# A change to a kernel

A Trainium2 kernel in Tile. Each change is traced through the code before it is run; then its result is given, and at the end why.

## The inputs

From the reference program:

~~~python
D_MODEL = 1024
BATCH = 1
SEQ = 256
DEPTH = 2
GRID_W = 64
CTX_LEN = 256
D_FF = 2816
N_MOD = 9
N_BRANCH = 3
FOURIER_GROUPS = 4
FOURIER_CH = 64
RET_HEADS = 6
RET_QK = 32
RET_V = 64
RET_CHUNK = 128
DIFF_HEADS = 6
DIFF_QK = 32
DIFF_V = 64
Q_BLOCK = 128
ROPE_BASE = 10000.0
EPS = 1e-6
F_W = FOURIER_GROUPS * FOURIER_CH
RET_QW = RET_HEADS * RET_QK
RET_VW = RET_HEADS * RET_V
DIFF_QW = DIFF_HEADS * 2 * DIFF_QK
DIFF_VW = DIFF_HEADS * DIFF_V
D_IN = F_W + 2 * RET_QW + 2 * RET_VW + 2 * DIFF_QW + DIFF_VW + N_BRANCH * D_MODEL
kernel_name = "hybrid_fourier_retention_diffattn_dit"
_drawn_inputs = setup_inputs
def setup_inputs(seed: int = 0) -> dict:
    key = jax.random.key(seed)
    ks = jax.random.split(key, 20)
    f32 = jnp.float32
    def nrm(k, shape, scale):
        return jax.random.normal(k, shape, f32) * scale
    base_logit = jnp.log(2.0 ** (5.0 + jnp.arange(RET_HEADS, dtype=f32)) - 1.0)
    return {
        "x": nrm(ks[0], (BATCH, SEQ, D_MODEL), 1.0),
        "c": nrm(ks[1], (BATCH, D_MODEL), 1.0),
        "ctx": nrm(ks[2], (BATCH, CTX_LEN, D_MODEL), 1.0),
        "c_ctx": nrm(ks[3], (D_MODEL,), 1.0),
        "w_ada": nrm(ks[4], (DEPTH, D_MODEL, N_MOD * D_MODEL), 0.5 * D_MODEL ** -0.5),
        "b_ada": nrm(ks[5], (DEPTH, N_MOD * D_MODEL), 0.02),
        "norm_g": 1.0 + nrm(ks[6], (DEPTH, 3, D_MODEL), 0.02),
        "ffn_w1": nrm(ks[7], (DEPTH, 2, D_MODEL, D_FF), D_MODEL ** -0.5),
        "ffn_w3": nrm(ks[8], (DEPTH, 2, D_MODEL, D_FF), D_MODEL ** -0.5),
        "ffn_w2": nrm(ks[9], (DEPTH, 2, D_FF, D_MODEL), D_FF ** -0.5),
        "w_in": nrm(ks[10], (DEPTH, D_MODEL, D_IN), D_MODEL ** -0.5),
        "ret_decay_logit": base_logit + nrm(ks[11], (DEPTH, 2, RET_HEADS), 0.01),
        "diff_lambda": nrm(ks[12], (DEPTH, 4, DIFF_QK), 0.1),
        "diff_subln": 1.0 + nrm(ks[13], (DEPTH, DIFF_V), 0.02),
        "w_branch_f": nrm(ks[14], (DEPTH, F_W, D_MODEL), F_W ** -0.5),
        "w_branch_r": nrm(ks[15], (DEPTH, RET_VW, D_MODEL), RET_VW ** -0.5),
        "w_branch_d": nrm(ks[16], (DEPTH, DIFF_VW, D_MODEL), DIFF_VW ** -0.5),
        "w_out": nrm(ks[17], (DEPTH, D_MODEL, D_MODEL), D_MODEL ** -0.5),
        "final_g": 1.0 + nrm(ks[18], (D_MODEL,), 0.02),
    }
def setup_inputs(seed=0):
    import zlib
    import numpy as np
    out = dict(_drawn_inputs(seed))
    spreads = {}
    factors = {'norm_g': 5.538, 'diff_subln': 26.972, 'final_g': 8.547}
    for name, (base, spread) in spreads.items():
        noise = np.random.default_rng([zlib.crc32(name.encode()), seed]).standard_normal(out[name].shape)
        drawn = base * np.exp(spread * noise) if base else spread * noise
        out[name] = jnp.asarray(drawn.astype(out[name].dtype))
    for name, factor in factors.items():
        out[name] = (out[name] * factor).astype(out[name].dtype)
    return out
~~~

## The kernel

This version passes the check below. Parts that the changes do not touch are left out, as marked.

~~~python
import math
from contextlib import ExitStack
from itertools import zip_longest
import numpy as np
import concourse.bass as bass
import concourse.tile as tile
from concourse import mybir
from concourse._compat import with_exitstack
F32 = mybir.dt.float32
F32R = mybir.dt.float32r
AF = mybir.ActivationFunctionType
ALU = mybir.AluOpType
AX = mybir.AxisListType
P = 128
D = 1024
KD = D // P
L = 256
NTOK = 2 * L
DEPTH = 2
DFF = 2816
KF = DFF // P
NMOD = 9
GRID_W = 64
HEADS = 6
QK = 32
DV = 64
EPS = 1e-6
SCALE = QK ** -0.5
O_F, O_RQ, O_RK, O_RV, O_RG, O_DQ, O_DK, O_DV, O_GT = 0, 256, 448, 640, 1024, 1408, 1792, 2176, 2560
def _constants():
# ... lines 31 to 33 left out
    def swap(half):
        m = np.zeros((P, P), f32)
        for p in range(P):
            m[p ^ half, p] = 1.0
        return m
    out["k_perm"] = np.stack([swap(16), swap(8)], 1)
    def inv(dim):
        return (10000.0 ** (-(np.arange(0, dim, 2, dtype=f32) / f32(dim)).astype(np.float64))).astype(f32)
# ... lines 42 to 56 left out
    for g in range(2):
        s = slice(64 * g, 64 * g + 64)
        cc[s, 0, s] = np.cos(ph)
        cc[s, 1, s] = np.sin(ph)
# ... lines 61 to 67 left out
def dit_kernel(ctx: ExitStack, tc: tile.TileContext, I: dict, out: bass.AP):
    nc = tc.nc
    v, s, te, gp, sy = nc.vector, nc.scalar, nc.tensor, nc.gpsimd, nc.sync
    const = ctx.enter_context(tc.tile_pool(name="const", bufs=1))
    xp = ctx.enter_context(tc.tile_pool(name="xp", bufs=1))
    hp = ctx.enter_context(tc.tile_pool(name="hp", bufs=1))
    wr = ctx.enter_context(tc.tile_pool(name="wr", bufs=4))
    wh = ctx.enter_context(tc.tile_pool(name="wh", bufs=4))
    sm = ctx.enter_context(tc.tile_pool(name="sm", bufs=2))
    ps = ctx.enter_context(tc.tile_pool(name="ps", bufs=2, space=bass.MemoryType.PSUM))
    def psum(name):
        return ps.tile([P, 2, 512], F32, tag="ps", name=name)
    def psum_bg(name):
        return ps.tile([P, 2, 512], F32, tag="psf", name=name)
    def cload(name, shape):
        t = const.tile(shape, F32, name=name)
        sy.dma_start(t, I[name])
        return t
    ident = cload("k_ident", [P, P])
    rows = sm.tile([P, L], F32, tag="h", name="rows")[0:72, 0:P]
# ... lines 88 to 91 left out
    ones = const.tile([P, P], F32, name="ones")
    v.memset(ones, 1.0 / D)
    bones = const.tile([P, P], F32, name="bones")
# ... lines 95 to 97 left out
    ones32 = const.tile([P, 32], F32, name="ones32")
    v.memset(ones32, 1.0)
    eps = const.tile([P, 1], F32, name="eps")
    v.memset(eps, EPS)
    X = [xp.tile([P, KD, NTOK], F32, tag="x", name="xT")]
    dram = ctx.enter_context(tc.tile_pool(name="dram", bufs=1, space=bass.MemoryType.DRAM))
    colT = const.tile([P, 72], F32, name="colT")
    pt = psum("pt_rows")
    te.transpose(pt[:, 0, 0:72], rows[0:72, :], ident[0:72, 0:72])
    v.tensor_copy(colT, pt[:, 0, 0:72])
    cs = const.tile([P, KD, 2], F32, name="cs")
# ... lines 109 to 112 left out
    for l in range(DEPTH):
        modT.append(const.tile([P, NMOD, KD, 2], F32, name=f"modT{l}"))
        biasT.append(const.tile([P, NMOD * KD], F32, name=f"biasT{l}"))
    amod = [const.tile([P, 3, KD, 2], F32, name=f"amod{l}") for l in range(DEPTH)]
    gmod = [const.tile([P, 3, KD, 2], F32, name=f"gmod{l}") for l in range(DEPTH)]
    def load_bias(l):
        br = sm.tile([P, L], F32, tag="h", name=f"brow{l}")[0:72, 0:P]
        sy.dma_start(br, I["b_ada"][l].rearrange("(k p) -> k p", p=P))
        pb = psum_bg(f"pb{l}")
        te.transpose(pb[:, 0, 0:72], br, ident[0:72, 0:72])
        v.tensor_copy(biasT[l], pb[:, 0, 0:72])
    def modulated(l, m):
        if m % 3 == 1:
            n = m // 3
            v.scalar_tensor_tensor(amod[l][:, n], modT[l][:, m], 1.0, ng[:, l, n].unsqueeze(2).to_broadcast([P, KD, 2]),
                                   op0=ALU.add, op1=ALU.mult)
        if m in (2, 5, 8):
            v.tensor_scalar_mul(gmod[l][:, (2, 8, 5).index(m)], modT[l][:, m], 0.5)
    def ada_first(l, hf, pool, c32):
        pa = psum_bg(f"pa{l}")
        for k in range(KD):
            w = wr.tile([P, 2, 512], F32, tag="wr", name="wada")
# ... lines 135 to 140 left out
        mrow = pool.tile([64, 512], F32, tag="mrow", name="mrow")
        v.tensor_copy(mrow, pa[0:64, 0, :])
        for b in range(4):
            te.transpose(pa[:, 1, b * 64:(b + 1) * 64], mrow[:, b * P:(b + 1) * P], ident[0:64, 0:64])
        k4 = slice(4 * hf, 4 * hf + 4)
        v.tensor_tensor(modT[l][:, 0:2, k4],
                        pa[:, 1, 0:256].rearrange("p (b m r) -> p m b r", b=4, m=2)[:, :, :, 0:2],
                        biasT[l][:, 0:16].rearrange("p (m k) -> p m k", m=2)[:, :, k4].unsqueeze(3)
                        .to_broadcast([P, 2, 4, 2]), ALU.add)
        v.scalar_tensor_tensor(amod[l][:, 0, k4], modT[l][:, 1, k4], 1.0,
                               ng[:, l, 0, k4].unsqueeze(2).to_broadcast([P, 4, 2]), op0=ALU.add, op1=ALU.mult)
        yield
    def ada(l, m, pool):
        acc = pool.tile([P, 2, D], F32, tag="aacc", name="aacc")
        for k in range(KD):
            w = wr.tile([P, D], F32, tag="wr", name="wada")
            sy.dma_start(w, I["w_ada"][l, k * P:(k + 1) * P, m * D:(m + 1) * D])
            for t in range(2):
                if k == 0:
                    v.tensor_scalar_mul(acc[:, t], w, cs[:, k, t:t + 1])
                else:
                    v.scalar_tensor_tensor(acc[:, t], w, cs[:, k, t:t + 1], acc[:, t], op0=ALU.mult, op1=ALU.add)
            yield
        pa = psum_bg(f"pa{l}_{m}")
        for q in range(4):
            te.matmul(pa[32 * q:32 * q + 32, 0, :], ones32, acc[:, q % 2, (q // 2) * 512:(q // 2 + 1) * 512],
                      start=True, stop=True, tile_position=(0, 32 * q))
        mrow = pool.tile([P, 512], F32, tag="mrow", name="mrow")
        v.tensor_copy(mrow, pa[:, 0, :])
        for b in range(4):
            te.transpose(pa[:, 1, b * P:(b + 1) * P], mrow[:, b * P:(b + 1) * P], ident)
        v.tensor_tensor(modT[l][:, m].rearrange("p (h b) t -> p h b t", h=2),
                        pa[:, 1, :].rearrange("p (b h t r) -> p h b t r", b=4, h=2, t=2)[:, :, :, :, 0],
                        biasT[l][:, 8 * m:8 * m + 8].rearrange("p (h b) -> p h b", h=2).unsqueeze(3)
                        .to_broadcast([P, 2, 4, 2]), ALU.add)
        modulated(l, m)
        yield
    pending = []
    def background(n):
        while n > 0 and pending:
            try:
                next(pending[0])
                n -= 1
            except StopIteration:
                pending.pop(0)
    def weave(main, fill, share):
        due = 0.0
        live = True
        for _ in main:
            due += share
            while live and due >= 1:
                due -= 1
                live = next(fill, "end") != "end"
        for _ in fill:
            pass
    def split(srcs, nk, n, own=None):
        pool, tag = own or (wh, "w")
        raw = wr.tile([P, nk, n], F32, tag="wr", name="wraw")
        o = 0
        for src in srcs:
            wd = src.shape[-1]
            sy.dma_start(raw[:, :, o:o + wd], src)
            o += wd
        if tag == "v":
            hi, lo = (pool.tile([P, 3, NTOK], F32R, tag=f"v{i}", name=x).rearrange("p a b -> p (a b)")[:, 0:nk * n]
                      .rearrange("p (k n) -> p k n", k=nk) for i, x in enumerate(("whi", "wlo")))
        else:
            hi = pool.tile([P, nk, n], F32R, tag=tag + "hi", name="whi")
            lo = pool.tile([P, nk, n], F32R, tag=tag + "lo", name="wlo")
        split_act(hi, lo, raw)
        return hi, lo
    def rowsof(w, k0, nk, c0, n):
        return w[k0 * P:(k0 + nk) * P, c0:c0 + n].rearrange("(k p) n -> p k n", p=P)
    def mm3(o, wt, k, c0, x, start, stop):
        hi, lo = wt
        xh, xl = x
        a, b = hi[:, k, c0:c0 + P], lo[:, k, c0:c0 + P]
        te.matmul(o, a, xh, start=start, stop=False)
        te.matmul(o, a, xl, start=False, stop=False)
        te.matmul(o, b, xh, start=False, stop=stop)
    def split_act(hi, lo, src):
        s.copy(hi, src)
        v.tensor_tensor(lo, src, hi.bitcast(F32), ALU.subtract)
    def rsqrt(y, t, ms):
        s.activation(y, ms, AF.Abs_reciprocal_sqrt, bias=eps)
        v.tensor_tensor(t, y, y, ALU.mult)
        v.scalar_tensor_tensor(t, ms, EPS, t, op0=ALU.add, op1=ALU.mult)
        v.tensor_scalar(t, t, -0.5, 1.5, op0=ALU.mult, op1=ALU.add)
        v.tensor_tensor(y, y, t, ALU.mult)
    class Stats:
        def __init__(self, name):
            self.name, self.n = name, [0, 0]
            self.acc = sm.tile([P, NTOK], F32, tag="acc", name=f"acc_{name}", bufs=1)
            self.rstd = sm.tile([P, NTOK], F32, tag="rstd", name=f"rstd_{name}", bufs=1)
        def add(self, k, t, close=True):
            c = slice(t * L, (t + 1) * L)
            if self.n[t] == 0:
                s.activation(self.acc[:, c], X[0][:, k, c], AF.Square)
            else:
                sq = sm.tile([P, L], F32, tag="sq", name="sq")
                s.activation(sq, X[0][:, k, c], AF.Square)
                v.tensor_tensor(self.acc[:, c], self.acc[:, c], sq, ALU.add)
            self.n[t] += 1
            if self.n[t] == KD and close:
                self.close(t)
        def close(self, t):
            c = slice(t * L, (t + 1) * L)
            ms = psum(f"ms_{self.name}{t}")[:, 0, 0:L]
            te.matmul(ms, ones, self.acc[:, c], start=True, stop=True)
            tmp = sm.tile([P, L], F32, tag="sq", name="rtmp")
            rsqrt(self.rstd[:, c], tmp, ms)
    def norm_mod(st, l, n, nt, hhi, hlo, ks=range(KD)):
        for t in range(nt // L):
            c = slice(t * L, (t + 1) * L)
            for k in ks:
                h = sm.tile([P, L], F32, tag="h", name="h")
                v.tensor_tensor(h, X[0][:, k, c], st.rstd[:, c], ALU.mult)
                s.activation(h, h, AF.Identity, scale=amod[l][:, n, k, t:t + 1], bias=modT[l][:, 3 * n, k, t:t + 1])
                split_act(hhi[:, k, c], hlo[:, k, c], h)
    def residual(gate, d, t, acc):
        c = slice(t * L, (t + 1) * L)
        v.scalar_tensor_tensor(X[0][:, d, c], acc[:, c], gate[:, d, t:t + 1], X[0][:, d, c],
                               op0=ALU.mult, op1=ALU.add)
    def product(acc, chunks, x, nt, apart=False, outer=False, tiles=2):
        xh, xl = x
        last = chunks[-1][1] + chunks[-1][2] - 1
        for c in ([slice(t * L, (t + 1) * L) for t in range(nt // L)] if apart else [slice(0, nt)]):
            for ms in ([(m,) for m in range(tiles)] if outer else [range(tiles)]):
                for wt, k0, n in chunks:
                    for k in range(n):
                        for m in ms:
                            mm3(acc[:, m, c], wt, k, m * P, (xh[:, k0 + k, c], xl[:, k0 + k, c]),
                                k0 + k == 0, k0 + k == last)
            yield
    def run(gen):
        for _ in gen:
            pass
    def new_h(name):
        return (hp.tile([P, KD, NTOK], F32R, tag="hhi", name=f"hhi_{name}"),
                hp.tile([P, KD, NTOK], F32R, tag="hlo", name=f"hlo_{name}"))
    def load(w, kt, c0, r0=0, pool=None, tags=()):
        return [(split([rowsof(w, r0 + k, min(4, kt - k), c0, 2 * P)], min(4, kt - k), 2 * P,
                       pool and (pool, tags[k // 4])), k, min(4, kt - k))
                for k in range(0, kt, 4)]
    def to_residual(w, kt, x, nt, gate, st, pool, tags, r0=0):
        for cg in range(4):
            acc = psum("py")
            last = st is not None and cg == 3
            if last:
                chunks = load(w, kt, cg * 2 * P, r0, pool, tags)
                for t, _ in enumerate(product(acc, chunks, x, nt, apart=True, outer=True)):
                    for d in range(2):
                        residual(gate, 2 * cg + d, t, acc[:, d])
                        st.add(2 * cg + d, t)
            else:
                for k in range(0, kt, 4):
                    n = min(4, kt - k)
                    wt = split([rowsof(w, r0 + k, n, cg * 2 * P, 2 * P)], n, 2 * P)
                    for i in range(n):
                        for m in range(2):
                            mm3(acc[:, m, 0:nt], wt, i, m * P, (x[0][:, k + i, 0:nt], x[1][:, k + i, 0:nt]),
                                k + i == 0, k + i == kt - 1)
                    yield
                for t in range(nt // L):
                    for d in range(2):
                        residual(gate, 2 * cg + d, t, acc[:, d])
                        if st is not None:
                            st.add(2 * cg + d, t)
    def ffn(l, f, nt, st, mods, rest=None):
        hhi, hlo = new_h(f"f{l}{f}")
        w1, w3, w2 = I["ffn_w1"][l, f], I["ffn_w3"][l, f], I["ffn_w2"][l, f]
        if rest is None:
            first = [load(w, KD, 0) for w in (w1, w3)]
            norm_mod(st, l, 2 * f, nt, hhi, hlo)
            st = Stats(f"f{l}{f}")
        with tc.tile_pool(name=f"ffn{l}{f}", bufs=1) as fp:
            steps = (ada(*m, fp) for m in mods)
            pending[:] = [x for x in steps]
            total = len(mods) * (KD + 1)
            state = [0, 0]
            def tick():
                state[0] += 1
                want = min(total, -(-total * state[0] // 56))
                background(want - state[1])
                state[1] = max(want, state[1])
            for half, (g0, g1) in enumerate(((0, 6), (6, 11))):
                nk = 2 * (g1 - g0)
                ghi = fp.tile([P, 12, NTOK], F32R, tag="ghi", name="ghi")
                glo = fp.tile([P, 12, NTOK], F32R, tag="glo", name="glo")
                for g in range(g0, g1):
                    p1, p3 = psum("p1"), psum_bg("p3")
                    if g == 0 and rest is not None:
                        for k0 in (0, 4):
                            wts = [split([rowsof(w, k0, 4, 0, 2 * P)], 4, 2 * P) for w in (w1, w3)]
                            for _ in zip(rest, range(KD if k0 == 0 else 1)):
                                pass
                            norm_mod(st, l, 2 * f, nt, hhi, hlo, range(k0, k0 + 4))
                            for acc, wt in zip((p1, p3), wts):
                                for k in range(4):
                                    for m in range(2):
                                        mm3(acc[:, m, 0:nt], wt, k, m * P, (hhi[:, k0 + k, 0:nt], hlo[:, k0 + k, 0:nt]),
                                            k0 + k == 0, k0 + k == KD - 1)
                        st = Stats(f"f{l}{f}")
                    elif g == 0:
                        for _ in zip_longest(*[product(acc, c, (hhi, hlo), nt, apart=True) for acc, c in zip((p1, p3), first)]):
                            pass
                    else:
                        for acc, w in ((p1, w1), (p3, w3)):
                            run(product(acc, load(w, KD, g * 2 * P), (hhi, hlo), nt))
                            tick()
                            tick()
                    j = slice(2 * (g - g0), 2 * (g - g0) + 2)
                    gt = fp.tile([P, 2, NTOK], F32, tag="gt", name="gt")[:, :, 0:nt]
                    s.activation(gt, p1[:, :, 0:nt], AF.Silu)
                    v.tensor_tensor(gt, gt, p3[:, :, 0:nt], ALU.mult)
                    split_act(ghi[:, j, 0:nt], glo[:, j, 0:nt], gt)
                for _ in to_residual(w2, nk, (ghi, glo), nt, gmod[l][:, f], st if half else None, fp, ("a", "b", "c"), 2 * g0):
                    tick()
        return st
    mixer_consts = {}
    def load_mixer_consts():
        mixer_consts.update(perm=cload("k_perm", [P, 2, P]), rope=cload("k_rope", [P, 4, L]),
                            dist=cload("k_dist", [P, 384]))
    lgs, lams, slns = [], [], []
    def mixer_scalars(l):
        z = sm.tile([P, 12], F32, tag="z", name="z", bufs=1)
        sy.dma_start(z, I["ret_decay_logit"][l].rearrange("a h -> (a h)").unsqueeze(0).to_broadcast([P, 12]))
        e = sm.tile([P, 12], F32, tag="z1", name="z1", bufs=1)
# ... lines 369 to 371 left out
        r = sm.tile([P, 12], F32, tag="z2", name="z2", bufs=1)
        v.tensor_scalar_add(r, e, 2.0)
        v.reciprocal(r, r)
        v.tensor_tensor(r, r, e, ALU.mult)
        r2 = sm.tile([P, 12], F32, tag="z3", name="z3", bufs=1)
        v.tensor_tensor(r2, r, r, ALU.mult)
        q = sm.tile([P, 12], F32, tag="z4", name="z4", bufs=1)
        v.memset(q, 1.0 / 17)
        for i in range(7, -1, -1):
            v.tensor_tensor(q, q, r2, ALU.mult)
            v.tensor_scalar_add(q, q, 1.0 / (2 * i + 1))
        v.tensor_tensor(q, q, r, ALU.mult)
        lg = const.tile([P, 4, 12], F32, name=f"lg{l}")
        v.tensor_scalar_min(z, z, 0.0)
        v.scalar_tensor_tensor(lg[:, 0], q, -2.0, z, op0=ALU.mult, op1=ALU.add)
        v.tensor_scalar_mul(lg[:, 1], lg[:, 0], -1.0)
        v.tensor_scalar_mul(lg[:, 2], lg[:, 0], float(L))
        lgs.append(lg)
        lv = sm.tile([P, 4, QK], F32, tag="lv", name="lv", bufs=1)
        sy.dma_start(lv, I["diff_lambda"][l].rearrange("a d -> (a d)").unsqueeze(0).to_broadcast([P, 4 * QK]))
        pr = sm.tile([P, 2, QK], F32, tag="lvp", name="lvp", bufs=1)
        v.tensor_tensor(pr, lv[:, 0:4:2], lv[:, 1:4:2], ALU.mult)
        ls = sm.tile([P, 2], F32, tag="lvs", name="lvs", bufs=1)
        v.reduce_sum(ls, pr, axis=AX.X)
        s.activation(ls, ls, AF.Exp)
        lam_init = 0.8 - 0.6 * math.exp(-0.3 * l)
        nlam = const.tile([P, 1], F32, name=f"nlam{l}")
# ... lines 399 to 401 left out
        sl = const.tile([P, 1], F32, name=f"subln{l}")
# ... lines 403 to 406 left out
    def mixer(l, nq, st):
        nt = NTOK
        nqt = nq // P
        lg, nlam, sln = lgs[l], lams[l], slns[l]
        perm, rope, dist = (mixer_consts[k] for k in ("perm", "rope", "dist"))
        hhi, hlo = new_h(f"m{l}")
        win = I["w_in"][l]
        def hx(k, n):
            return hhi[:, k, 0:n], hlo[:, k, 0:n]
        later = []
        def drain():
            while later:
                later.pop(0)()
        def proj(segs, n, evac, get=psum, apart=False):
            width = sum(wd for sg in segs for _, wd in sg)
            acc = get("pj")
# ... lines 423 to 429 left out
            def weights(c):
                return split([rowsof(win, 4 * c, 4, c0, wd) for c0, wd in runs], 4, width)
            if apart:
                chunks = [(weights(c), 4 * c, 4) for c in range(2)]
                yield
                for _ in product(acc, chunks, (hhi, hlo), n, apart=True, tiles=len(segs)):
                    yield
            else:
                for c in range(2):
                    wt = weights(c)
                    for k in range(4):
                        kk = 4 * c + k
                        for j in range(len(segs)):
                            mm3(acc[:, j, 0:n], wt, k, j * P, hx(kk, n), kk == 0, kk == KD - 1)
                    drain()
                    if c == 0:
# ... lines 446 to 449 left out
        with tc.tile_pool(name=f"mx{l}", bufs=1) as mp:
            br = [mp.tile([P, n, nq], F32, name=f"br{i}_{l}") for i, n in enumerate((2, 3, 3))]
            mixed = [None, mp.tile([P, 4, nq], F32, name=f"mixB{l}")]
            ml = ExitStack()
            mq = ml.enter_context(tc.tile_pool(name=f"mq{l}", bufs=1))
            mt = ml.enter_context(tc.tile_pool(name=f"mt{l}", bufs=2))
            def roped(dst, a, n, which, parts):
                rt = mt.tile([P, 2, L], F32, tag="rt", name="rt")
                raw, t1 = rt[:, 0], rt[:, 1]
                s.copy(raw, a[:, 0:L])
                if n > L:
                    for t, (p0, p1) in zip(dst, parts):
                        s.copy(t[0:p1 - p0, L:n], a[p0:p1, L:n])
                def rotate():
                    pp = psum_bg("pp")
                    te.matmul(pp[:, 0, 0:L], perm[:, which], raw, start=True, stop=True)
                    v.tensor_tensor(t1, raw, rope[:, 2 * which], ALU.mult)
                    v.tensor_tensor(raw, pp[:, 0, 0:L], rope[:, 2 * which + 1], ALU.mult)
                    for t, (p0, p1) in zip(dst, parts):
                        v.tensor_tensor(t[0:p1 - p0, 0:L], t1[p0:p1], raw[p0:p1], ALU.add)
                later.append(rotate)
            rqt = mq.tile([P, 2, NTOK], F32, tag="aT0", name="rq")
            rkt = mq.tile([P, 2, NTOK], F32, tag="aT1", name="rk")
            rq, rk = [rqt[:, 0], rqt[:, 1]], [rkt[:, 0], rkt[:, 1]]
            def rev(j, a):
                if j == 0:
                    roped([rq[0]], a, nq, 0, [(0, P)])
                else:
                    roped([rk[0]], a, nt, 0, [(0, P)])
            first = [proj([[(O_RQ, P)], [(O_RK, P)]], nt, rev, apart=True),
                     proj([[(O_RQ + P, 64), (O_RK + P, 64)]], nt,
                          lambda j, a: roped([rq[1], rk[1]], a, nt, 0, [(0, 64), (64, P)]), apart=True)]
            for p in first:
                next(p)
            norm_mod(st, l, 1, nt, hhi, hlo)
            st = Stats(f"m{l}")
            shared = nq > L
            if shared:
                kept = dram.tile([P, KD, NTOK], F32, name="kept")
                sy.dma_start(kept, X[0])
            for _ in zip_longest(*first):
                pass
            stacks = {}
            def stack_places():
                if shared:
                    both = xp.tile([P, KD, NTOK], F32R, tag="x", name="qk")
                    return both[:, 0:4], both[:, 4:8]
                return (mq.tile([P, 4, nq], F32R, tag="qs", name="qs", bufs=2),
                        mq.tile([P, 4, NTOK], F32R, tag="ks", name="ks", bufs=2))
            def stack(q, k, qs, ks, heads, tags):
                ENG = (v.tensor_copy, s.copy)
                n = 0
                for src, dst, lows in ((k, ks, (0, 0, 1)), (q, qs, (0, 1, 0))):
                    w, rows = dst.shape[-1], slice(0, 32 * heads)
                    part = [(mt if tags[i] == "rt" else mq).tile([P, NTOK], F32R, tag=tags[i], name=f"part{i}")[rows, 0:w]
                            for i in range(2)]
                    split_act(part[0], part[1], src[rows, 0:w])
# ... lines 507 to 513 left out
            def stacked(j, tags=("rt", "rt")):
                stacks[j] = stack_places()
                yield from stack(dq[j], dk[j], *stacks[j], 4, tags)
            def proj_tok(c0, dst):
                accs = [psum("pv"), psum_bg("pv")]
                for c in range(KD // 2):
                    hi, lo = split([rowsof(win, c * 2, 2, c0, 384)], 2, 384)
                    for j in range(4):
                        o = accs[j // 2][:, j % 2, 0:384]
                        ts = slice(j * P, (j + 1) * P)
                        for k in range(2):
                            kk = 2 * c + k
                            te.matmul(o, hhi[:, kk, ts], hi[:, k], start=(kk == 0), stop=False)
                            te.matmul(o, hhi[:, kk, ts], lo[:, k], start=False, stop=False)
                            te.matmul(o, hlo[:, kk, ts], hi[:, k], start=False, stop=(kk == KD - 1))
                    if c == 1:
                        drain()
                for j in range(4):
                    s.copy(dst[:, j], accs[j // 2][:, j % 2, 0:384])
            rv = mq.tile([P, 4, HEADS * DV], F32, tag="v0", name="rv")
            proj_tok(O_RV, rv)
            rstacks = [stack_places()]
            if shared:
                both = mp.tile([P, 4, nq], F32R, tag="mixA", name="qk2")
# ... lines 538 to 540 left out
            for i in range(2):
                run(stack(rq[i], rk[i], *rstacks[i], (4, 2)[i], ("g0", "g1")))
            dv = mq.tile([P, 4, HEADS * DV], F32, name="dv")
            proj_tok(O_DV, dv)
            dq = [mq.tile([P, nq], F32, name=f"dq{j}") for j in range(3)]
            dk = [mq.tile([P, NTOK], F32, name=f"dk{j}") for j in range(3)]
            uT, rg = br[2][:, 0:2], mixed[1][:, 0:3]
            def silu2(j, a):
                s.activation(rg[:, j], a, AF.Tanh, scale=0.5)
                v.scalar_tensor_tensor(rg[:, j], rg[:, j], 1.0, a, op0=ALU.add, op1=ALU.mult)
            def projections():
                yield from proj([[(O_DK, P)], [(O_DK + P, P)]], nt,
                                lambda j, a: roped([dk[j]], a, nt, 1, [(0, P)]), psum_bg)
                yield from proj([[(O_F, P)], [(O_F + P, P)]], nq,
                                lambda j, a: s.copy(uT[:, j, 0:nq], a), psum_bg)
                yield from proj([[(O_RG, P)], [(O_RG + P, P)]], nq,
                                silu2, psum_bg)
                yield from proj([[(O_DQ, P)], [(O_DQ + P, P)]], nq,
                                lambda j, a: roped([dq[j]], a, nq, 1, [(0, P)]), psum_bg)
                drain()
                yield from stacked(0, ("g0", "g1"))
                yield from proj([[(O_RG + 2 * P, P)]], nq,
                                lambda j, a: silu2(2, a), psum_bg)
                yield from proj([[(O_DK + 2 * P, P)]], nt,
                                lambda j, a: roped([dk[2]], a, nt, 1, [(0, P)]), psum_bg)
                yield from proj([[(O_DQ + 2 * P, P)]], nq,
                                lambda j, a: roped([dq[2]], a, nq, 1, [(0, P)]), psum_bg)
                drain()
            def fourier():
                dftc = wr.tile([P, 2, P], F32, tag="wr", name="dftc")
                sy.dma_start(dftc, I["k_dftc"])
                dftl = wr.tile([P, 2, 2, L], F32, tag="wr", name="dftl")
                sy.dma_start(dftl, I["k_dftl"])
                fa = mixed[0].rearrange("p k n -> p (k n)").rearrange("p (t a b c) -> p t a b c", t=nqt, a=2, b=2)
                for tt in range(nqt):
                    pf = psum("pf")
                    for ct in range(2):
                        te.matmul(pf[:, 0, ct * 256:(ct + 1) * 256], uT[:, ct, tt * P:(tt + 1) * P],
                                  dftc.rearrange("p a b -> p (a b)"), start=True, stop=True)
                    s.copy(fa[:, tt].rearrange("p a b c -> p (a b c)"), pf[:, 0])
                for t in range(nq // L):
                    pf = psum("pf2")
                    for ct in range(2):
                        for lt in range(2):
# ... lines 585 to 588 left out
            def readout(n, finish):
                for j in range(3):
                    o = br[n][:, j, 0:nq]
                    tmp = mt.tile([P, 2, NTOK], F32, tag="big", name="osq")
                    y, t = tmp[:, 0, 0:nq], tmp[:, 1, 0:nq]
                    s.activation(y, o, AF.Square)
                    ms = psum("po")[:, 0, 0:nq]
                    te.matmul(ms, bones, y, start=True, stop=True)
                    rsqrt(y, t, ms)
                    finish(j, o, y)
            def retention():
                for j in range(HEADS // 2):
                    masks = []
                    mask = mq.tile([P, 4, 384], F32, tag="v1", name="mask")
                    for h in (2 * j, 2 * j + 1):
                        lf, lb = slice(h, h + 1), slice(6 + h, 7 + h)
                        m1, m2 = mask[:, 2 * (h % 2)], mask[:, 2 * (h % 2) + 1]
                        m3 = mt.tile([P, NTOK], F32, tag="rt", name="m3")[:, 0:384]
                        v.tensor_scalar(m1, dist, 0.0, lg[:, 0, lf], op0=ALU.max, op1=ALU.mult)
                        v.tensor_scalar(m2, dist, 0.0, lg[:, 1, lb], op0=ALU.min, op1=ALU.mult)
                        v.tensor_tensor(m1, m1, m2, ALU.add)
                        s.activation(m1, m1, AF.Exp)
                        v.tensor_tensor(m1[:, P:2 * P], m1[:, P:2 * P], ident, ALU.add)
                        s.activation(m2, dist, AF.Exp, scale=lg[:, 0, lf], bias=lg[:, 2, lf])
                        s.activation(m3, dist, AF.Exp, scale=lg[:, 1, lb], bias=lg[:, 2, lb])
                        v.tensor_tensor(m2, m2, m3, ALU.add)
                        masks.append((m1, m2))
                    for t in range(nq // L):
                        keys = (0, 1, 2, 3) if t == 0 else (2, 3)
                        sds = []
                        for i in range(2):
                            h = 2 * j + i
                            hq, hk = rstacks[h // 4]
                            pS = psum("pS")
                            sd = mt.tile([P, 4, L], F32, tag="big", name="sd")
                            for n, jt in enumerate(keys):
                                te.matmul(pS[:, n // 2, (n % 2) * L:(n % 2 + 1) * L], hk[0:96, h % 4, jt * P:(jt + 1) * P],
                                          hq[0:96, h % 4, t * L:(t + 1) * L], start=True, stop=True)
                            for n, jt in enumerate(keys):
                                o = pS[:, n // 2, (n % 2) * L:(n % 2 + 1) * L]
                                w0 = P - P * (jt % 2)
                                mk = masks[i][0 if jt // 2 == t else 1]
                                v.scalar_tensor_tensor(sd[:, n], o, SCALE, mk[:, w0:w0 + L], op0=ALU.mult, op1=ALU.mult)
                            sds.append(sd)
                            yield
                        pO = psum("pO")
                        for n, jt in enumerate(keys):
                            for i in range(2):
# ... lines 637 to 641 left out
            def retention_out(j, o, y):
                v.tensor_tensor(y, y, rg[:, j, 0:nq], ALU.mult)
                v.scalar_tensor_tensor(o, o, 0.5, y, op0=ALU.mult, op1=ALU.mult)
            weave(retention(), projections(), 0.8 if nq > L else 1.5)
            mixed[0] = mp.tile([P, 4, nq], F32, tag="mixA", name="mixA")
            fourier()
            readout(1, retention_out)
            def attention():
                late = None
                for j in range(HEADS // 2):
                    if late is not None:
# ... lines 653 to 655 left out
                        late = None
                    if shared and j > 0:
                        yield from stacked(j)
                    qs, ks = stacks[j]
                    if not shared and j < 2:
                        yield from stacked(j + 1)
                    for t in range(nq // L):
                        k0, nk = (0, 4) if t == 0 else (2, 2)
                        aT = [mq.tile([P, 4, L], F32, tag=f"aT{i}", name=f"aT{i}") for i in range(2)]
                        for it in range(2):
                            for i in range(2):
                                ts = slice(t * L + it * P, t * L + (it + 1) * P)
                                pS = psum("pD")
                                nm = mt.tile([P, 2], F32, tag="nm", name="nm")
                                sums = mt.tile([P, 2], F32, tag="sums", name="sums")
                                ex = mt.tile([P, 2, 512], F32, tag="big", name="ex")
                                for m in range(2):
                                    te.matmul(pS[:, m, 0:nk * P], qs[0:96, 2 * i + m, ts],
                                              ks[0:96, 2 * i + m, k0 * P:(k0 + nk) * P], start=True, stop=True)
                                v.reduce_max(nm, pS[:, :, 0:nk * P], axis=AX.X)
                                v.tensor_scalar_mul(nm, nm, -SCALE)
# ... lines 677 to 679 left out
                                v.reciprocal(sums, sums)
                                v.tensor_tensor(sums[:, 1:2], sums[:, 1:2], nlam, ALU.mult)
                                v.tensor_scalar_mul(ex[:, 0, 0:nk * P], ex[:, 0, 0:nk * P], sums[:, 0:1])
                                v.scalar_tensor_tensor(ex[:, 1, 0:nk * P], ex[:, 1, 0:nk * P], sums[:, 1:2],
                                                       ex[:, 0, 0:nk * P], op0=ALU.mult, op1=ALU.add)
                                def values(j=j, t=t, it=it, i=i, k0=k0, nk=nk, ex=ex, aT=aT):
                                    pT = psum("pT")
                                    for kt in range(nk):
                                        te.transpose(pT[:, 0, kt * P:(kt + 1) * P], ex[:, 1, kt * P:(kt + 1) * P], ident)
# ... lines 689 to 692 left out
                                    def pv():
                                        for kt in range(nk):
                                            for i in range(2):
                                                h = 2 * j + i
                                                te.matmul(pT[DV * i:DV * (i + 1), 1, 0:L],
                                                          dv[:, k0 + kt, h * DV:(h + 1) * DV], aT[i][:, kt],
                                                          start=(kt == 0), stop=(kt == nk - 1),
                                                          tile_position=(0, DV * i))
                                        v.tensor_copy(br[2][:, j, t * L:(t + 1) * L], pT[:, 1, 0:L])
# ... lines 702 to 713 left out
            def attention_out(j, o, y):
                v.scalar_tensor_tensor(o, o, sln, y, op0=ALU.mult, op1=ALU.mult)
            wb = [(I["w_branch_f"][l], 2), (I["w_branch_r"][l], 3), (I["w_branch_d"][l], 3)]
            def merged(n, get, pool):
                w, nk = wb[n]
                bh = pool.tile([P, 3, NTOK], F32R, tag="v0", name="bh")[:, 0:nk, 0:nq]
                bl = pool.tile([P, 3, NTOK], F32R, tag="v1", name="bl")[:, 0:nk, 0:nq]
                split_act(bh, bl, br[n][:, :, 0:nq])
                late = None
                for d in range(0, KD, 2):
                    acc = get("pg")
                    for c in range(2):
                        wt = split([rowsof(win, 4 * c, 4, O_GT + n * D + d * P, 256)], 4, 256)
                        for k in range(4):
                            kk = 4 * c + k
                            for m in range(2):
                                mm3(acc[:, m, 0:nq], wt, k, m * P, hx(kk, nq), kk == 0, kk == KD - 1)
                            if k == 1:
                                yield
# ... lines 733 to 735 left out
                    gts = [pool.tile([P, NTOK], F32, tag=f"g{m}", name="gt")[:, 0:nq] for m in range(2)]
                    for m in range(2):
                        s.activation(gts[m], acc[:, m, 0:nq], AF.Tanh, scale=0.5)
                    wt = split([rowsof(w, 0, nk, d * P, 256)], nk, 256)
                    def branch(d=d, gts=gts, wt=wt):
                        acc = get("pb")
                        for m in range(2):
                            for k in range(nk):
                                mm3(acc[:, m, 0:nq], wt, k, m * P, (bh[:, k], bl[:, k]), k == 0, k == nk - 1)
                        for m in range(2):
                            o, gt = mixed[d // 4][:, d % 4 + m], gts[m]
                            to = o if n == 0 else gt
                            v.scalar_tensor_tensor(to, gt, 1.0, acc[:, m, 0:nq], op0=ALU.add, op1=ALU.mult)
                            if n > 0:
                                v.tensor_tensor(o, o, gt, ALU.add)
# ... lines 751 to 753 left out
            def fills():
                yield from merged(0, psum_bg, mq)
                yield from merged(1, psum_bg, mq)
# ... lines 757 to 759 left out
            if shared:
                X[0] = xp.tile([P, KD, NTOK], F32, tag="x", name="xT")
                sy.dma_start(X[0], kept)
            with tc.tile_pool(name=f"mm{l}", bufs=1) as mm:
                run(merged(2, psum_bg, mm))
                mhi = mm.tile([P, KD, NTOK], F32R, name="mhi")
                mlo = mm.tile([P, KD, NTOK], F32R, name="mlo")
# ... lines 767 to 771 left out
    st = Stats("x")
    with tc.tile_pool(name="xin", bufs=1) as xi:
        c32 = xi.tile([P, KD, 32], F32, name="c32")
        v.memset(c32, 0.0)
        v.tensor_copy(c32[:, :, 0:2], cs)
        with tc.tile_pool(name="xl", bufs=1) as xl:
            xr = [xl.tile([P, D], F32, name=f"xr{t}") for t in range(4)]
# ... lines 779 to 796 left out
        st = ffn(0, 0, NTOK, st, [(0, m) for m in range(2, 8)], ada_first(0, 1, xi, c32))
# ... lines 798 to 800 left out
    st = mixer(0, NTOK, st)
    load_bias(1)
    st = ffn(0, 1, NTOK, st, [(0, 8)] + [(1, m) for m in range(4)])
    st = ffn(1, 0, NTOK, st, [(1, m) for m in range(4, 9)])
    st = mixer(1, L, st)
    st = ffn(1, 1, L, st, [])
    with tc.tile_pool(name="outp", bufs=2) as op:
        xg = op.tile([P, KD, L], F32, name="xg")
        for k in range(KD):
            v.scalar_tensor_tensor(xg[:, k], X[0][:, k, 0:L], fg[:, k:k + 1], st.rstd[:, 0:L], op0=ALU.mult, op1=ALU.mult)
        for t in range(2):
# ... lines 812 to 814 left out
            ot = op.tile([P, D], F32, tag="ot", name="ot")
            s.copy(ot, pt.rearrange("p a b -> p (a b)"))
            sy.dma_start(out[0, t * P:(t + 1) * P, :], ot)
_INS = ["x", "c", "ctx", "c_ctx", "w_ada", "b_ada", "norm_g", "ffn_w1", "ffn_w3", "ffn_w2", "w_in",
        "ret_decay_logit", "diff_lambda", "diff_subln", "w_branch_f", "w_branch_r", "w_branch_d", "w_out", "final_g"]
def kernel(**inputs):
# ... lines 821 to 827 left out
    for name, a in arrays.items():
        args[name] = nc.dram_tensor(name, a.shape, mybir.dt.from_np(a.dtype), kind="ExternalInput").ap()
    o = nc.dram_tensor("out", (1, L, D), F32, kind="ExternalOutput").ap()
# ... lines 831 to 835 left out
~~~

## The check

Each version is built for the chip and then run in the instruction-level simulator with its race detector on. The run must end, and the outputs must be finite and agree with the reference within bounds. A version can fail by a data race, a semaphore race, a deadlock, NaN or inf, wrong values, a read of memory that it has not written, or a refusal by the build. The simulator fills memory that was never written with NaN and refuses most reads of bytes that still belong to an earlier tile. Tile gives a tile its slot at its first write; tiles of one tag take their slots in the order in which the code first writes them, while other ready work may be reordered; a deadlock over slots is found when the kernel is built. The race detector takes semaphore waits and drains, with what follows from them, as order. Queue order serves between TensorE's matmuls and transposes, except in the row-tile case below; on another engine it does not order a compute instruction's write after an earlier compute instruction's read, whatever the distance. It also counts as data races, when nothing orders them, two engines on one PSUM bank and 32-partition quadrant, reads included; two matmuls from different row tiles of one tiling mode into one bank and quadrant; and two Pool instructions in which different Q7 cores both read or both write the same 16 partitions, the cores being counted from each operand's start partition. A wait on an engine's compute instruction covers its earlier compute instructions. Most reads of SBUF or PSUM bytes last written under another tensor's name are refused, padding included.

## Change 1, to the kernel above

~~~diff
--- before.py
+++ after.py
@@ -223,10 +223,9 @@
         v.tensor_tensor(lo, src, hi.bitcast(F32), ALU.subtract)
     def rsqrt(y, t, ms):
         s.activation(y, ms, AF.Abs_reciprocal_sqrt, bias=eps)
-        v.tensor_tensor(t, y, y, ALU.mult)
-        v.scalar_tensor_tensor(t, ms, EPS, t, op0=ALU.add, op1=ALU.mult)
-        v.tensor_scalar(t, t, -0.5, 1.5, op0=ALU.mult, op1=ALU.add)
-        v.tensor_tensor(y, y, t, ALU.mult)
+        v.scalar_tensor_tensor(t, ms, EPS, y, op0=ALU.add, op1=ALU.mult)
+        v.scalar_tensor_tensor(t, t, -0.5, y, op0=ALU.mult, op1=ALU.mult)
+        v.scalar_tensor_tensor(y, t, 1.5, y, op0=ALU.add, op1=ALU.mult)
     class Stats:
         def __init__(self, name):
             self.name, self.n = name, [0, 0]
@@ -249,18 +248,36 @@
             te.matmul(ms, ones, self.acc[:, c], start=True, stop=True)
             tmp = sm.tile([P, L], F32, tag="sq", name="rtmp")
             rsqrt(self.rstd[:, c], tmp, ms)
-    def norm_mod(st, l, n, nt, hhi, hlo, ks=range(KD)):
-        for t in range(nt // L):
+    def norm_mod(st, l, n, ts, hhi, hlo, ks=range(KD)):
+        for t in ts:
             c = slice(t * L, (t + 1) * L)
             for k in ks:
                 h = sm.tile([P, L], F32, tag="h", name="h")
                 v.tensor_tensor(h, X[0][:, k, c], st.rstd[:, c], ALU.mult)
                 s.activation(h, h, AF.Identity, scale=amod[l][:, n, k, t:t + 1], bias=modT[l][:, 3 * n, k, t:t + 1])
                 split_act(hhi[:, k, c], hlo[:, k, c], h)
+    def enter(st, l, n, nt, hhi, hlo, products):
+        for t in range(nt // L):
+            if t > 0:
+                st.close(t)
+            norm_mod(st, l, n, (t,), hhi, hlo)
+            for p in products:
+                next(p)
+        for p in products:
+            run(p)
     def residual(gate, d, t, acc):
         c = slice(t * L, (t + 1) * L)
         v.scalar_tensor_tensor(X[0][:, d, c], acc[:, c], gate[:, d, t:t + 1], X[0][:, d, c],
                                op0=ALU.mult, op1=ALU.add)
+    def products(accs, chunks, x, nt):
+        for c in [slice(t * L, (t + 1) * L) for t in range(nt // L)]:
+            for parts in zip(*chunks):
+                for k in range(parts[0][2]):
+                    for acc, (wt, k0, n) in zip(accs, parts):
+                        for m in range(2):
+                            mm3(acc[:, m, c], wt, k, m * P, (x[0][:, k0 + k, c], x[1][:, k0 + k, c]),
+                                k0 + k == 0, k0 + k == KD - 1)
+            yield
     def product(acc, chunks, x, nt, apart=False, outer=False, tiles=2):
         xh, xl = x
         last = chunks[-1][1] + chunks[-1][2] - 1
@@ -291,7 +308,7 @@
                 for t, _ in enumerate(product(acc, chunks, x, nt, apart=True, outer=True)):
                     for d in range(2):
                         residual(gate, 2 * cg + d, t, acc[:, d])
-                        st.add(2 * cg + d, t)
+                        st.add(2 * cg + d, t, close=(t == 0))
             else:
                 for k in range(0, kt, 4):
                     n = min(4, kt - k)
@@ -311,8 +328,6 @@
         w1, w3, w2 = I["ffn_w1"][l, f], I["ffn_w3"][l, f], I["ffn_w2"][l, f]
         if rest is None:
             first = [load(w, KD, 0) for w in (w1, w3)]
-            norm_mod(st, l, 2 * f, nt, hhi, hlo)
-            st = Stats(f"f{l}{f}")
         with tc.tile_pool(name=f"ffn{l}{f}", bufs=1) as fp:
             steps = (ada(*m, fp) for m in mods)
             pending[:] = [x for x in steps]
@@ -334,7 +349,7 @@
                             wts = [split([rowsof(w, k0, 4, 0, 2 * P)], 4, 2 * P) for w in (w1, w3)]
                             for _ in zip(rest, range(KD if k0 == 0 else 1)):
                                 pass
-                            norm_mod(st, l, 2 * f, nt, hhi, hlo, range(k0, k0 + 4))
+                            norm_mod(st, l, 2 * f, range(2), hhi, hlo, range(k0, k0 + 4))
                             for acc, wt in zip((p1, p3), wts):
                                 for k in range(4):
                                     for m in range(2):
@@ -342,8 +357,8 @@
                                             k0 + k == 0, k0 + k == KD - 1)
                         st = Stats(f"f{l}{f}")
                     elif g == 0:
-                        for _ in zip_longest(*[product(acc, c, (hhi, hlo), nt, apart=True) for acc, c in zip((p1, p3), first)]):
-                            pass
+                        enter(st, l, 2 * f, nt, hhi, hlo, [products((p1, p3), first, (hhi, hlo), nt)])
+                        st = Stats(f"f{l}{f}")
                     else:
                         for acc, w in ((p1, w1), (p3, w3)):
                             run(product(acc, load(w, KD, g * 2 * P), (hhi, hlo), nt))
@@ -481,14 +496,12 @@
                           lambda j, a: roped([rq[1], rk[1]], a, nt, 0, [(0, 64), (64, P)]), apart=True)]
             for p in first:
                 next(p)
-            norm_mod(st, l, 1, nt, hhi, hlo)
+            shared = nq > L
+            enter(st, l, 1, nt, hhi, hlo, first)
             st = Stats(f"m{l}")
-            shared = nq > L
             if shared:
                 kept = dram.tile([P, KD, NTOK], F32, name="kept")
                 sy.dma_start(kept, X[0])
-            for _ in zip_longest(*first):
-                pass
             stacks = {}
             def stack_places():
                 if shared:
~~~

### Trace

1. The hunks, in order.
 - `rsqrt`: four VectorE instructions become three, over `y`, `t` and `ms` (PSUM).
 - `norm_mod`: takes an iterable `ts` instead of `nt`.
 - New `enter`: per half `t`, optionally `st.close(t)` (PSUM tag "ps", one "sq" tile), `norm_mod`, then one `next` per product generator.
 - New `products`: two accumulators interleaved per k, yielding per half.
 - `to_residual`, last column group: `close=(t == 0)`, so half 1 is not closed there.
 - `ffn`: the `norm_mod` and `Stats` lines move to the `g == 0` branch; the `rest` branch passes `range(2)`.
 - `mixer`: `norm_mod` and the `zip_longest` drive become `enter(st, l, 1, nt, hhi, hlo, first)`; the store of `kept` now follows the products.

2. `rsqrt`. Does the algebra hold? With m = ms + EPS, the first instruction gives t = m·y, the second t = -0.5·m·y², the third y = (1.5 - 0.5·m·y²)·y. The old lines gave the same Newton step. Operands: `ms` is the only PSUM tensor input of the first instruction, and `y` is in SBUF. The PSUM page of the Trainium skill allows VectorE one PSUM tensor input, so this is legal. In `readout`, `y` and `t` are separate halves of `tmp`, so no partial overlap arises. In-place use is exact and elementwise. The factor 1.5 - 0.5·m·y² stays of order one. Nothing wrong here.

3. `norm_mod` callers. The remaining direct call passes `range(2)` with `nt = NTOK` = 512, so halves 0 and 1, as before. `enter` passes `(t,)`. Every printed call fits the new signature.

4. Who closes half 1 now? In the last group, `st.add(6, 1, close=False)` and `st.add(7, 1, close=False)` bring n[1] to 8 without a close. Consumers:
 - `mixer(0, ...)`: `nt = NTOK`, so `enter` runs t = 0, 1 and closes half 1.
 - `ffn(0, 1, NTOK)` and `ffn(1, 0, NTOK)`: same, through the `g == 0` branch with `rest is None`.
 - `mixer(1, L, st)`: `nt = NTOK` inside the mixer, so half 1 is closed.
 - `ffn(1, 1, L)`: only half 0 is read, and it is closed in `to_residual`; the final `st.rstd[:, 0:L]` likewise.
 - `ffn(0, 0)` goes through `rest`. `Stats("x")` is filled in lines left out, and `add` keeps its default `close=True`; the deferral does not touch it on the printed lines.
 So every half of `rstd` that is read has a writer.

5. Does the new `Stats` overwrite the old `acc` (bufs=1) before the deferred close reads it? `st = Stats(...)` stands after `enter` in both places, and its first write comes at the first later `add`. The read of the old `acc` in `close(1)` precedes that in code. No inverted order on "acc" or "rstd".

6. `products` in `ffn`. `first` is two lists of two chunks (wt, 0, 4), (wt, 4, 4). `zip(*chunks)` pairs them. First trip: t=0, k=0, `p1` bank 0 with start (0 + 0 == 0). Middle: k0 + k = 4, neither start nor stop. Last: k0 + k = 7 == KD - 1, stop. For each bank the half-0 group is finished before the half-1 start clears that bank's bits, since all k of half 0 run first. Clearing bits leaves the data, so half 0 survives. The `wh` pool holds 4 pairs of weights, and exactly 4 are live through both halves.

7. PSUM slots in `ffn`. `ps` has `bufs=2`, and each tile is [P, 2, 512] F32 = 4 KiB, two banks. Tags "ps" and "psf" together take all 8 banks. After half 0, `p1` holds one "ps" slot and `p3` one "psf" slot. `st.close(1)` then first-writes `ms`, the second "ps" tile. The earlier `py` has its last reads in `residual`, coded earlier, and half 0's `ms` was read out by its own `rsqrt`. One slot can come free, so `ms` gets it. The ffn use is sound.

8. PSUM slots in `mixer`: which tag do the two projections use? `def proj(segs, n, evac, get=psum, apart=False)` and `acc = get("pj")`. Both entries of `first` pass `apart=True` and no `get`, so both accumulators are tag "ps". Two such tiles fill the tag's two slots. Lines 423 to 429 follow `acc = get("pj")` and are left out, but the tag is already set by `psum`.

9. Run `enter` by hand for `mixer(0, NTOK, st)`, nt // L = 2.
 - Before it, `for p in first: next(p)` runs each generator to the bare `yield` after its weights. No PSUM write yet.
 - t=0: no close; `norm_mod` fills columns 0..255 of `hhi` and `hlo`. `next(first[0])` runs `product`'s first `c`, writing columns 0:256 of pj0, which takes one "ps" slot. `next(first[1])` does so for pj1, which takes the other. Each stops at `product`'s per-`c` `yield`.
 - t=1: `st.close(1)` executes `ms = psum(...)[:, 0, 0:L]` and `te.matmul(ms, ones, ...)`. This is the third "ps" tile, so its first write needs pj0 or pj1 released.

10. Can either be released first? A tile is released after all its accessors. pj0's half-1 matmuls come from the second `c` of `product`, reached only by the next `next(p)`, after `norm_mod(st, l, n, (1,), ...)`. Those matmuls read `hhi[:, k, 256:512]`, which `norm_mod` makes from `st.rstd[:, 256:512]`, which `rsqrt` makes from this same `ms`. The same holds for pj1. So `ms` waits for a slot of pj0 or pj1, and both wait for `ms`. Could reordering help by giving `ms` a slot ahead of pj1? First writes of one tag keep code order: pj0, pj1, ms. The cycle stands on every schedule.

11. Was the cycle present before? There, `close(1)` ran inside `to_residual`, so its `ms` was written and read before pj0 and pj1 were first written. The deferral into `enter` makes it.

12. Remaining place: the move of the `kept` store. `X[0]` is read by the store, and no printed line between the old and new position writes X or reuses its slot; `stack_places` comes later. No harm.

13. Weighing. The arithmetic, the stats lifetime and the ffn path hold. The mixer's third live "ps" tile closes a dependency cycle, certain and independent of timing, met when slots are allocated during the build. No earlier build objection shows in the printed lines. The forecast is a deadlock over PSUM slots, first at `mixer(0, ...)`.

Verdict before the run: it deadlocks (chance of passing: 3 in 100).

### Result

The version deadlocked.

~~~text
DeadlockException: Deadlock detected!
Tile whi_3308 (needed by I-3310, InstTensorCopy from kernel.py::222) is waiting for a slot of tag 'whi' (without tag= or offset=, a tile's tag is its name) of pool 'wh' (bufs=4); all of that tag's slots are held by whi_3032, whi_3039, whi_3047, whi_3054.
Tile wraw_3503 (needed by I-3504, InstDMACopy from kernel.py::202) is waiting for a slot of tag 'wr' of pool 'wr' (bufs=4); all of that tag's slots are held by wraw_3306, wraw_3336, wraw_3382, wraw_3412.
Tile ms_f001_3170 (needed by I-3171, InstMatmult from kernel.py::248) is waiting for a slot of tag 'ps' of pool 'ps' (bufs=2); all of that tag's slots are held by pj_3028, pj_3043.
Tile mask_3840 (needed by I-3842, InstTensorScalarPtr from kernel.py::620) is waiting for a slot of tag 'v1' of pool 'mq0' (bufs=1); all of that tag's slots are held by mask_3633.
If the tiles on a line above must be live at the same time, raise bufs= for their tag or give some of them another tag.
  line 844, in kernel: with tile.TileContext(nc) as tc:
~~~

## Trying a fix

Step 10 found this cycle: ms_f001_3170 waits for tag ps (bufs=2), held by pj_3028 and pj_3043. The four held whi slots are the paused projections' weights; the wraw and mask lines likely follow. The deferred close needs a free psf slot.

~~~diff
--- before.py
+++ after.py
@@ -243,7 +243,7 @@
             if self.n[t] == KD and close:
                 self.close(t)
-        def close(self, t):
+        def close(self, t, get=psum):
             c = slice(t * L, (t + 1) * L)
-            ms = psum(f"ms_{self.name}{t}")[:, 0, 0:L]
+            ms = get(f"ms_{self.name}{t}")[:, 0, 0:L]
             te.matmul(ms, ones, self.acc[:, c], start=True, stop=True)
             tmp = sm.tile([P, L], F32, tag="sq", name="rtmp")
@@ -260,5 +260,5 @@
         for t in range(nt // L):
             if t > 0:
-                st.close(t)
+                st.close(t, psum_bg)
             norm_mod(st, l, n, (t,), hhi, hlo)
             for p in products:
~~~

In the mixer both projections sit in ps, so psf is free for ms until `proj_tok`'s `pv` and then the rotations come later. In ffn p3 holds one of two psf slots and ms takes the other; the next p3 follows its release. PSUM stays at eight banks, and other closes keep ps. The remaining risk is a second fault behind the build failure, in the new rsqrt values or in left-out lines; the code read so far shows none. Chance of passing: 88 in 100.

The patched version passed the check.

The pass confirms that `ms` in tag `psf` breaks the wait; the patched version was not run on a chip. The patch cures the fault for the check and keeps every part of the change, at the price of the second `psf` slot beside `p3` in `ffn`. Giving one entry of `first` `get=psum_bg` would be another place, not run. The `rsqrt` hunk was not tested alone.

## Why change 1 failed

The rule that decides the case comes from the stated behaviour of Tile: tiles of one tag share its `bufs` slots and are first written in code order, so no schedule can give `ms` its slot ahead of the `pj` tiles. In the kernel before the change, `close` of half 1 ran inside `to_residual`, before either `pj` was written.

On a chip. The build stops while the instructions are being ordered, so no program exists and nothing reaches a chip.

The trace in hindsight. Steps 8 to 10 hold and decided it. The message's two `pj` holders settle the doubt of step 8 about the left-out part of `proj`, and the wait is in `mixer(0, ...)`, as forecast. The patched version's pass supports the clearances of steps 2, 4, 5 and 12, since it keeps those edits. Step 7's case, `ms` beside `p1` in tag `ps`, was not shown: the failing version stopped in the build, and the patched one puts that `ms` in `psf`. Step 4 rests partly on left-out lines for the mixer's own call of `to_residual`.

To carry over. When a change moves a computation with its own tile, in PSUM or SBUF, to a point where earlier tiles of its tag still have uses to come, count the live tiles of that tag against `bufs`, and check whether a holder's remaining work depends on the new tile.
